# A change to a kernel

A Trainium2 kernel in raw Bass. Each change is traced through the code before it is run; then its result is given, and at the end why.

## The inputs

From the reference program:

~~~python
D_MODEL = 2048
BATCH = 1
SEQ = 128
DEPTH = 1
DEC_BATCH = 1
DEC_SEQ = 256
PAST_LEN = 128
GRID_W = 64
HEAD_DIM = 128
D_MIX = D_MODEL
D_ATTN = D_MIX // 2
D_CONV = D_MIX - D_ATTN
N_HEADS = D_ATTN // HEAD_DIM
N_KV_HEADS = 2
GQA_GROUP = N_HEADS // N_KV_HEADS
D_KV = N_KV_HEADS * HEAD_DIM
CONV_WIDTH = 3
N_EXPERTS = 16
EC_CAPACITY_FACTOR = 2
D_FF_EXPERT = D_MODEL // 2
Q_BLOCK = 128
ROPE_THETA = 10000.0
RMS_EPS = 1e-6
D_IN_PROJ = D_ATTN + 2 * D_KV + 3 * D_CONV
N_MOD = 6
kernel_name = "hybrid_attn_shortconv_ec_moe_dit_step"
_drawn_inputs = setup_inputs
def setup_inputs(seed: int = 0) -> dict:
    key = jax.random.key(seed)
    ks = jax.random.split(key, 24)
    f32 = jnp.float32
    nrm = lambda k, shape, s: jax.random.normal(k, shape, f32) * s
    d_in_s = D_MODEL ** -0.5
    return {
        "x_prompt": nrm(ks[0], (BATCH, SEQ, D_MODEL), 1.0),
        "x_sample": nrm(ks[1], (DEC_BATCH, DEC_SEQ, D_MODEL), 1.0),
        "cache_k": nrm(ks[2], (DEC_BATCH, DEPTH, PAST_LEN, N_KV_HEADS, HEAD_DIM), 1.0),
        "cache_v": nrm(ks[3], (DEC_BATCH, DEPTH, PAST_LEN, N_KV_HEADS, HEAD_DIM), 1.0),
        "c": nrm(ks[4], (DEC_BATCH, D_MODEL), 1.0),
        "c_ctx": nrm(ks[5], (D_MODEL,), 1.0),
        "w_ada": nrm(ks[6], (DEPTH, D_MODEL, N_MOD * D_MODEL), 0.5 * d_in_s),
        "b_ada": nrm(ks[7], (DEPTH, N_MOD * D_MODEL), 0.02),
        "g_norm1": 1.0 + nrm(ks[8], (DEPTH, D_MODEL), 0.02),
        "w_in": nrm(ks[9], (DEPTH, D_MODEL, D_IN_PROJ), d_in_s),
        "g_q": 1.0 + nrm(ks[10], (DEPTH, HEAD_DIM), 0.02),
        "g_k": 1.0 + nrm(ks[11], (DEPTH, HEAD_DIM), 0.02),
        "conv_w": nrm(ks[12], (DEPTH, CONV_WIDTH, D_CONV), CONV_WIDTH ** -0.5),
        "g_attn_out": 1.0 + nrm(ks[13], (DEPTH, D_ATTN), 0.02),
        "g_conv_out": 1.0 + nrm(ks[14], (DEPTH, D_CONV), 0.02),
        "w_out": nrm(ks[15], (DEPTH, D_MIX, D_MODEL), D_MIX ** -0.5),
        "g_norm2": 1.0 + nrm(ks[16], (DEPTH, D_MODEL), 0.02),
        "w_router": nrm(ks[17], (DEPTH, D_MODEL, N_EXPERTS), d_in_s),
        "w_gate": nrm(ks[18], (DEPTH, N_EXPERTS, D_MODEL, D_FF_EXPERT), d_in_s),
        "w_up": nrm(ks[19], (DEPTH, N_EXPERTS, D_MODEL, D_FF_EXPERT), d_in_s),
        "w_down": nrm(ks[20], (DEPTH, N_EXPERTS, D_FF_EXPERT, D_MODEL), D_FF_EXPERT ** -0.5),
    }
def setup_inputs(seed=0):
    import zlib
    import numpy as np
    out = dict(_drawn_inputs(seed))
    spreads = {}
    factors = {'g_norm1': 2.997, 'g_q': 8.0, 'g_attn_out': 8.0, 'g_conv_out': 8.0, 'g_norm2': 8.0}
    for name, (base, spread) in spreads.items():
        noise = np.random.default_rng([zlib.crc32(name.encode()), seed]).standard_normal(out[name].shape)
        drawn = base * np.exp(spread * noise) if base else spread * noise
        out[name] = __import__('jax').numpy.asarray(drawn.astype(out[name].dtype))
    for name, factor in factors.items():
        out[name] = (out[name] * factor).astype(out[name].dtype)
    return out
~~~

## The kernel

This version passes the check below. Parts that the changes do not touch are left out, as marked.

~~~python
from contextlib import ExitStack
import numpy as np
import concourse.bass as bass
from concourse import mybir
F32 = mybir.dt.float32
F32R = mybir.dt.float32r
ALU = mybir.AluOpType
ACT = mybir.ActivationFunctionType
AX_X = mybir.AxisListType.X
P = 128
D = 2048
KC = D // P
T_CTX, T_LAT = 128, 256
T = T_CTX + T_LAT
NT = T // P
HD = 128
# ... lines 17 to 22 left out
D_KV = NKV * HD
N_MOD = 6
NE = 16
FF = D // 2
FC = FF // P
CAP_CTX, CAP_LAT = 2 * T_CTX // NE, 2 * T_LAT // NE
CAP = CAP_CTX + CAP_LAT
PAIRS = NE // 2
ES = 64
PW = 2 * ES
assert CAP <= ES
GRID_W = 64
EPS = 1e-6
SCALE = HD ** -0.5
SLOT = 4096
BLK = 512
UC = 256
UNIT = 8 * UC
RAW = 3
PARTS = 2
BANK = 512
COLS = [(0, T_CTX), (T_CTX, T)]
# ... lines 45 to 51 stand in the diff
PIECE_ENDS = [KC, 2 * KC, 2 * KC + KC // 2]
PIECE_SEM = [k % A_BUFS for k in range(KC)] + [k % B_BUFS for k in range(KC)] + 2 * [7, 8, 0, 1]
PIECE_FREE = [max(k - A_BUFS + 1, 0) for k in range(KC)] + [9, 10, 11, 12, 13, 14, 15, 16, 16] + [KC + k - B_BUFS + 1 for k in range(B_BUFS, KC)] + \
    [24, 25, 26, 28] + list(range(33, 37))
START_LOADS = [*range(12), "u0", *range(12, 19), "u1", *range(19, 24), "u2", *range(24, 28), "u3", *range(28, 34), "u4", 34, 35, "u5", 36, 37, "u6", 38, 39, "u7"]
PIECES_AT = {(0, 2): [16, 17], (1, 2): [18, 19, 20], (2, 2): [21, 22], (3, 2): [23, 24, 25], (4, 2): [26, 27, 28, 29], (5, 0): [30, 31],
# ... lines 58 to 61 left out
CTX_UNITS = NH // 2
# ... lines 63 to 65 left out
C_OFF = C_IOTA + ES
# ... lines 67 to 72 left out
WIDE = RING // 2
LAST = PER_PAIR * (PAIRS - 1)
FIRST_BANKS = [1, 2, 5, 6]
LAST_MATS = [("g", 0), ("u", 0), ("g", 1), ("u", 1)]
TAIL = [(0, 512), (512, 512), (1024, 512), (1536, 256), (1792, 256)]
TAIL_BANKS = [2, 3]
SEND_BANKS = [[4, 5, 6], [7, 0, 1]]
# ... lines 80 to 84 left out
WIDE_AT = [4, 0, 2, 6]
FIRST_LOADS = [4, 5, 6, 0, 1, 2, 3, 7]
HALF_FIRST = WIDE
ROWS_BANKS = [7, 1, 2, 5, 6]
def build(nc, x_prompt, x_sample, cache_k, cache_v, c, c_ctx, w_ada, b_ada, g_norm1, w_in, g_q, g_k, conv_w,
          g_attn_out, g_conv_out, w_out, g_norm2, w_router, w_gate, w_up, w_down, consts,
          y_prompt, y_sample, state_k, state_v):
    with ExitStack() as ctx:
        def sb(name, shape):
            return ctx.enter_context(nc.sbuf_tensor(name, shape, F32))
        def sem(name):
            return ctx.enter_context(nc.semaphore(name))
# ... lines 97 to 124 left out
        h2_rows = x_rows
# ... lines 126 to 129 left out
        at = [0]
# ... lines 131 to 147 left out
        at[0] = cu_at = KC * T - 3 * T
# ... lines 149 to 172 left out
        sq2, ssum2 = sq, ssum[0]
        ident = sb("ident", [P, P])
        iota_off = sb("iota", [P, ES + 1])
        iota, rank_off = iota_off[:, 0:ES], iota_off[:, ES:ES + 1]
# ... lines 177 to 179 left out
        ones = early[:, 32 * KC + KC * NE:32 * KC + KC * NE + P]
        rope = early[:, 32 * KC + KC * NE + P:]
        pick = early[:, 0:6 * ES]
# ... lines 183 to 193 left out
        perm_raw = sb("perm_raw", [P, 4 * KC]).rearrange("p (m n k) -> p m n k", m=2, n=2)
# ... lines 195 to 200 left out
        xs = moe_piece(KC * PW).rearrange("p (k s) -> p k s", k=KC)
# ... lines 202 to 208 left out
        slotP, affP = moe_piece(6 * PAIRS), moe_piece(6 * PAIRS)
# ... lines 210 to 220 left out
        RT = 64
        aff2 = rt[:, T:T + 2 * RT].rearrange("p (h e) -> p h e", h=2)
        work, mask, rank = (rt[0:RT, T + 2 * RT + n * T_LAT:T + 2 * RT + (n + 1) * T_LAT] for n in range(3))
# ... lines 224 to 226 left out
        top8 = rt[0:RT, small_at + 96:small_at + 104]
        rstd2 = stat[:, 20:20 + NT]
        psum = ctx.enter_context(nc.psum_tensor("psum", [P, 8, BANK], F32))
        bank = [psum[:, i, :] for i in range(8)]
# ... lines 231 to 243 left out
        moe_used, half_used = sem("moe_used"), sem("half_used")
        vec_turned, vec_ready, cond_ready = sem("vec_turned"), sem("vec_ready"), sem("cond_ready")
        x_turned, x_out_dve, x_out_act = sem("x_turned"), sem("x_out_dve"), sem("x_out_act")
        sq_ready, sq_added, sums_done = sem("sq_ready"), sem("sq_added"), sem("sums_done")
        var_ready, std_ready, inv_ready = sem("var_ready"), sem("std_ready"), sem("inv_ready")
# ... lines 249 to 254 left out
        prob_turned, probT_ready, o_done, o_out = sem("prob_turned"), sem("probT_ready"), sem("o_done"), sem("o_out")
        osq_ready, osq_added = sem("osq_ready"), sem("osq_added")
        csq_ready, csq_added = sem("csq_ready"), sem("csq_added")
        mix_ready = sem("mix_ready")
        out_acc, x1_ready = sem("out_acc"), sem("x1_ready")
        sq2_ready, sq2_added = sem("sq2_ready"), sem("sq2_added")
# ... lines 261 to 268 stand in the diff
        y_out, y_last, sent, added = sem("y_out"), sem("y_last"), sem("sent"), sem("added")
        last_out = sem("last_out")
        res_turned, res_out, g2_set, g2_turned, g2_out = sem("res_turned"), sem("res_out"), sem("g2_set"), sem("g2_turned"), sem("g2_out")
        y_hi_ready, y_lo_ready = sem("y_hi_ready"), sem("y_lo_ready")
        tail_y, tail_hi = sem("tail_y"), sem("tail_hi")
        y_scaled, row_sent, row_added = sem("y_scaled"), sem("row_sent"), sem("row_added")
# ... lines 275 to 286 left out
        U_OUT = 2 * D // UC
        U_ALL = U_QKV + U_CONV + U_OUT
        OUT_UNITS = [(0, 0), (1, 0), (0, 1), (1, 1)] + [(b, half) for b in range(2, U_OUT // 2) for half in range(2)]
        DRAINED = [[], [], [0], [1, 2], [3]] + [[s - 1] for s in range(5, U_OUT + 1)]
        def tail_slot(b, e):
            width = TAIL[b][1]
            flat = ring[:, WIDE_AT[min(b, WIDE - 1)]:WIDE_AT[min(b, WIDE - 1)] + 2, :].rearrange("p s n -> p (s n)")
            at = e * FC * width + (SLOT if b == WIDE else 0)
            return flat[:, at:at + FC * width].rearrange("p (f n) -> p f n", f=FC)
        class Chain:
            def __init__(self, eng, s):
                self.eng, self.s, self.n = eng, s, 0
            def link(self, ins):
                self.n += 1
                ins.then_inc(self.s, 1)
                self.eng.wait_ge(self.s, self.n)
        block = ctx.enter_context(nc.Block())
        @block.sync
        def _(sp):
            for n in range(NT):
                src = x_prompt[0] if n == 0 else x_sample[0, (n - 1) * P:n * P, :]
                sp.dma_start(x_rows[:, n, :], src).then_inc(x_in[n], 16)
            def piece_load(n):
# ... lines 310 to 313 left out
                if b < 2:
                    src = ada_rows[ks[0] * P:(ks[0] + 1) * P, 0:2 * D].rearrange("p (m n) -> p m n", m=2)[:, :, col:col + width]
                    sp.dma_start(piece_buf(n).rearrange("p (m n) -> p m n", m=2), src).then_inc(piece_in[PIECE_SEM[n]], 16)
                else:
                    for m in range(2):
                        src = ada_rows[ks[0] * P:(ks[-1] + 1) * P, m * D + col:m * D + col + width].rearrange("(k p) n -> p k n", p=P)
                        dst = piece_buf(n)[:, m * len(ks) * width:(m + 1) * len(ks) * width]
                        sp.dma_start(dst.rearrange("p (k n) -> p k n", n=width), src).then_inc(piece_in[PIECE_SEM[n]], 16)
# ... lines 322 to 356 left out
            def expert_load(pair, q, sub=None, mats=MATS):
                what, e = mats[q // 2]
                part, slot = q % 2, WIDE_AT[q % WIDE]
                if what == "d":
                    src = down_rows[bass.ds(pair * 2 * FF + e * FF + part * BLK, BLK), :].rearrange("(p j) n -> p j n", j=4)
                else:
                    src = (gate_rows if what == "g" else up_rows)[bass.ds(pair * 2 * D + e * D + part * 1024, 1024), :]\
                        .rearrange("(p k) n -> p k n", k=8)
                rows = src.shape[1]
                dst = ring[:, slot:slot + 2, :].rearrange("p s n -> p (s n)").rearrange("p (k n) -> p k n", k=rows)
                lo, hi = (0, rows) if sub is None else (sub * rows // 2, (sub + 1) * rows // 2)
                sp.dma_start(dst[:, lo:hi, :], src[:, lo:hi, :]).then_inc(moe_landed[q % WIDE], 16)
            def tail_load(b, half, e):
                col, width = TAIL[b]
                first = (PAIRS - 1) * 2 * FF + e * FF + half * BLK
                src = down_rows[first:first + BLK, col:col + width].rearrange("(p j) n -> p j n", j=4)
                sp.dma_start(tail_slot(b, e)[:, 4 * half:4 * half + 4, :], src).then_inc(tail_landed[b][half], 16)
            sp.wait_ge(unit_used, U_QKV + U_CONV)
            def first_load(slot):
                q = WIDE_AT.index(slot // 2 * 2)
                src = (up_rows if slot % 2 else gate_rows)[q // 2 * 1024:(q // 2 + 1) * 1024, :].rearrange("(p k) n -> p k n", k=8)
                dst = ring[:, slot, :].rearrange("p (k n) -> p k n", k=4)
                sp.dma_start(dst, src[:, q % 2 * 4:q % 2 * 4 + 4, :]).then_inc(moe_landed[q], 16)
            for slot in FIRST_LOADS:
# ... lines 381 to 388 left out
                if slot == 3:
                    sp.wait_ge(sums_done, 4)
                first_load(slot)
            for j in range(HALF_FIRST):
                sp.wait_ge(half_used, j + 1)
# ... lines 394 to 418 left out
        def _(pool):
            nc.gpsimd.memset(ones, 1.0).then_inc(ada_free, 1)
            nc.gpsimd.memset(cond, 0.0).then_inc(ada_free, 1)
            pool.wait_ge(w_used, len(PIECES))
            def ada_load(m, k, j):
                pool.wait_ge(ada_free, k + (KC * (m - 2) + 1))
                pool.dma_start(ada_buf[j], ada_rows[bass.ds(k * P, P), m * D:(m + 1) * D]).then_inc(ada_landed[j], 16)
# ... lines 426 to 434 left out
        def _(pe):
            def mm(out, lhsT, rhs, start, stop):
                return nc.tensor.matmul(out, lhsT, rhs, start=start, stop=stop, skip_group_check=True)
            pe.wait_ge(ident_in, 16)
            def turn_groups(groups, src, banks, done, free):
                for g in groups:
                    free(g)
                    for j in range(4):
                        last = nc.tensor.transpose(banks[g % len(banks)][:, j * P:(j + 1) * P], src(g, j), ident[:, :])
                    last.then_inc(done, 1)
# ... lines 445 to 453 left out
            nc.tensor.transpose(bank[2][:, 0:N_MOD * KC], bias_rows, ident[0:N_MOD * KC, 0:N_MOD * KC]).then_inc(vec_turned, 1)
# ... lines 455 to 463 left out
            def piece(n):
# ... lines 465 to 467 left out
                for kk, k in enumerate(ks):
                    for j in range(4):
                        at = (j // 2 * len(ks) + kk) * width + j % 2 * width // 2
# ... lines 471 to 477 left out
            for n in range(PIECE_ENDS[0]):
                piece(n)
                if n == KC // 2 - 1:
                    pe.wait_ge(ada_free, 2)
                    pe.wait_ge(sq_added, KC)
                    mm(bank[3][:, 0:T], ones, ssum1, True, True).then_inc(sums_done, 1)
            turn_start(0)
            def event(n):
                m, k = 2 + n // (KC + 1), n % (KC + 1)
                if k < KC:
                    t = KC * (m - 2) + k
                    if k == 0 and m > 2:
                        pe.wait_ge(mod_read, m - 2)
                    pe.wait_ge(ada_landed[t % 2], 16 * (t // 2 + 1))
                    ada(bank[0], k, ada_buf[t % 2], k == 0).then_inc(ada_free, 1)
                else:
                    pe.wait_ge(mod_rows_out, m - 1)
                    turn_mod(bank[0], mod_rows[0])
# ... lines 496 to 596 left out
            for s in range(U_CONV):
# ... lines 598 to 618 left out
                if s == ATT_END:
                    pe.wait_ge(osq_added, ATT_UNITS)
                    mm(bank[3][:, 0:T], ones, ssum[0], True, True).then_inc(sums_done, 1)
# ... lines 622 to 625 left out
            for n in range(4):
# ... lines 627 to 629 left out
                for j in range(2):
# ... lines 631 to 637 left out
                    if n == 0 and j == 0:
                        pe.wait_ge(csq_added, CCH)
                        mm(bank[4][:, 0:T], ones, ssum[1], True, True).then_inc(sums_done, 1)
            def out_half(b, half):
                u = U_QKV + U_CONV + 2 * b + half
                pe.wait_ge(lo_ready, u + 1)
                for j in range(2):
# ... lines 645 to 652 left out
                    if j == 0 and n < EVENTS_FRONT:
                        event(n)
            def router(chunks):
                for k in chunks:
                    j = 32 * (k % 4)
                    pe.wait_ge(x1_ready, k + 1)
                    for n, (lo, hi) in enumerate(COLS):
                        last = mm(bank[5 + n][j:j + NE, lo:hi], wr_gain3[n][:, k, :], xT[:, k, lo:hi], k < 4, k >= KC - 4)
                return last
            for b in range(2, U_OUT // 2):
                out_half(b, 0)
                if b == 6:
                    pe.wait_ge(router_ready, 1)
                    mm(bank[4][:, 0:NT * NE], ones, shift_sum.rearrange("p t e -> p (t e)"), True, True)
                    router(range(0, 10))
                if b == 7:
                    router(range(10, 14))
# ... lines 670 to 684 stand in the diff
            last.then_inc(logits_turned, 1)
            event(EVENTS_FRONT)
            rows_banks = [bank[n] for n in ROWS_BANKS]
            def rows_free(g):
                if g >= len(rows_banks):
# ... lines 690 to 713 stand in the diff
                    gather_quarter(q)
# ... lines 715 to 723 stand in the diff
                                  xs[:, k, e * ES:(e + 1) * ES], ring[:, slot + at, off:off + BLK], k == 0, k == KC - 1)
                return last
            def down(slot, e, part):
                for j in range(4):
                    rows = actT[:, j * P + part * ES:j * P + (part + 1) * ES]
                    for c in range(4):
                        row = ES * (c % 2 ^ e)
                        off = j % 2 * D + c * BLK
                        last = mm(bank[2 + c // 2][row:row + ES, :], rows, ring[:, slot + j // 2, off:off + BLK],
                                  part == 0 and j == 0, part == 1 and j == 3)
                return last
            def down_tail(b, out):
                width = TAIL[b][1]
                for f in range(FC):
                    if f % 4 == 0:
                        pe.wait_ge(tail_landed[b][f // 4], 32)
                    for e, rows in enumerate((actT, actT1)):
                        o = (f % 4) * P + (f // 4) * ES
                        last = mm(out[ES * e:ES * e + ES, 0:width], rows[:, o:o + ES], tail_slot(b, e)[:, f, :], f == 0, f == FC - 1)
                return last
            def turn_act(i, e, wait=True):
                pe.wait_ge(act_ready, 2 * i + (e + 1))
                for j in range(4):
                    last = nc.tensor.transpose(bank[4][:, j * P:(j + 1) * P], act[:, j * P:(j + 1) * P], ident[:, :])
# ... lines 748 to 754 left out
            def turn_res(groups):
                turn_groups(groups, rows_src, [bank[n] for n in RES_BANKS], res_turned, res_free)
            def send_rows(sends):
                for n in sends:
# ... lines 759 to 762 left out
                    rows = pickT[c % 2][:, t * P:(t + 1) * P]
                    mm(bank[ROW_BANKS[n]][:, :], rows, row_block(y_hi, c), True, False)
                    mm(bank[ROW_BANKS[n]][:, :], rows, row_block(y_lo, c), False, True).then_inc(row_sent, 1)
            def landed(i, q):
                pe.wait_ge(moe_landed[q % WIDE], 48 * i + 16 * (q // WIDE + 3))
            def turn_give(i, variants=2):
                pe.wait_ge(give_ready, i + 1)
                for n in range(variants):
                    for t in range(NT):
# ... lines 772 to 783 stand in the diff
                        pe.wait_ge(mod_rows_out, N_MOD - 2)
                        turn_mod(bank[2], act)
                    up_or_gate(WIDE_AT[q], "u", 0, q // 2, q % 2, 3, 1).then_inc(moe_used, 1)
            def round_of(i, first=False, last_pair=False, turns_res=False):
                mats = LAST_MATS if last_pair else MATS
                if first:
# ... lines 790 to 793 left out
                for q in range(WIDE if first else 0, 2 * len(mats)):
                    what, e = mats[q // 2]
                    part, slot = q % 2, WIDE_AT[q % WIDE]
                    if part == 0 and what == "g":
                        if e == 0:
                            pe.wait_ge(xs_ready, 4 * i + 4)
                        pe.wait_ge(sil_ready, 2 * i + e)
                    if part == 0 and what == "u":
                        pe.wait_ge(act_ready, 2 * i + e)
                    if part == 0 and what == "d":
                        if e == 1:
                            gather(i + 1)
                            pe.wait_ge(xs_ready, 4 * i + 5)
# ... lines 807 to 825 left out
                    if turns_res and q == 10:
                        pe.wait_ge(xs_ready, 4 * i + 8)
# ... lines 828 to 852 left out
            def send_last(b):
                first, width = TAIL[b]
# ... lines 855 to 859 left out
                for t in range(NT):
                    out, rows = bank[SEND_BANKS[b % 2][t]][:, 0:width], pickT[0][:, t * P:(t + 1) * P]
                    mm(out, rows, y_hi[:, first:first + width], True, False)
                    mm(out, rows, y_lo[:, first:first + width], False, True).then_inc(sent, 1)
            pe.wait_ge(rows_out, 12)
            pe.wait_ge(pick_ready, 1)
# ... lines 866 to 876 left out
        def _(act_e):
            a = act_e
            def copy(out, in_):
                return nc.scalar.activation(out, in_, ACT.Copy)
            a.dma_start(ident[:, :], consts[:, C_ID:C_ID + P]).then_inc(ident_in, 16)
            for src, row, n in ((c, V_C, 16), (c_ctx.rearrange("(a d) -> a d", a=1), V_CTX, 16), (g_norm1, V_G1, 16),
                                (g_norm2, V_G2, 16), (g_attn_out, V_GA, AC), (g_conv_out, V_GC, CCH)):
                a.dma_start(vec_rows[row:row + n, :], src[0].rearrange("(k p) -> k p", p=P)).then_inc(small_in, 16)
# ... lines 885 to 887 left out
            a.dma_start(iota_off[:, :], consts[:, C_IOTA:C_IOTA + ES + 1]).then_inc(small_in, 16)
            for g in range(1, 12, 2):
                a.wait_ge(x_turned, g + 1)
                t, kk = g // 4, g % 4 * 4
# ... lines 892 to 903 left out
            roots = [0]
            def root(ap):
                roots[0] += 1
                a.wait_ge(var_ready, roots[0])
                nc.scalar.activation(ap, ap, ACT.Sqrt).then_inc(std_ready, 1)
# ... lines 909 to 940 left out
            a.dma_start(perm_vec[:, 0:2, :].rearrange("p m (a b) -> p m a b", a=2),
                        b_ada[0, 3 * D:5 * D].rearrange("(m a p b) -> p m a b", m=2, a=2, p=P)).then_inc(vecs_in, 16)
# ... lines 943 to 967 left out
            for s in range(U_CONV + 1):
# ... lines 969 to 987 left out
                if 0 <= n < ATT_UNITS:
# ... lines 989 to 991 left out
                    for i in range(2):
                        src = bank[3][:, i * P:(i + 1) * P] if n < CTX_UNITS else bank[3 + i][:, 0:3 * P]
# ... lines 994 to 1035 left out
            def sq2_chunk(c):
                a.wait_ge(x1_ready, c + 1)
                if c >= 2:
                    a.wait_ge(sq2_added, c - 1)
                nc.scalar.activation(sq2[c % 2], xT[:, c, :], ACT.Square).then_inc(sq2_ready, 1)
# ... lines 1041 to 1045 left out
            a.wait_ge(logits_done, 1)
            copy(lg_parts[:, 0:T_CTX], bank[5][:, 0:T_CTX]).then_inc(logits_out, 1)
            root(rstd2)
            def rows_copy_out(groups):
                for g in groups:
                    a.wait_ge(rows_turned, g + 1)
                    part, half = g // NT // 2, g // NT % 2
                    nc.scalar.activation(h2_rows[:, g % NT, part * 1024:(part + 1) * 1024].rearrange("p (a b) -> p a b", a=8)[:, :, 64 * half:64 * half + 64],
                                         bank[ROWS_BANKS[g % len(ROWS_BANKS)]][:, :].rearrange("p (b a) -> p a b", a=8), ACT.Copy,
                                         scale=rstd2[:, g % NT:g % NT + 1]).then_inc(rows_out, 1)
            a.wait_ge(shifted, 1)
            nc.scalar.activation(lg, lg, ACT.Exp).then_inc(exp2_done, 1)
            a.wait_ge(inv_ready, 1)
            rows_copy_out(range(12))
            def silu(i, e, first):
                if first and e == 0:
                    a.wait_ge(half_used, WIDE)
# ... lines 1063 to 1102 left out
            for b, (first, width) in enumerate(TAIL):
                a.wait_ge(tail_y, b + 1)
                copy(y_hi[:, first:first + width], y_all[:, first:first + width]).then_inc(tail_hi, 1)
        @block.vector
        def _(v):
            ch = Chain(v, dve_chain)
            tt, ts, stt = nc.vector.tensor_tensor, nc.vector.tensor_scalar, nc.vector.scalar_tensor_tensor
            copy = nc.vector.tensor_copy
            for g in range(0, 12, 2):
                v.wait_ge(x_turned, g + 1)
                t, kk = g // 4, g % 4 * 4
# ... lines 1114 to 1118 left out
            for k in range(KC):
# ... lines 1120 to 1122 left out
                else:
                    v.wait_ge(sq_added, k)
                    tt(ssum1, ssum1, sq1[k % 2], ALU.add).then_inc(sq_added, 1)
            roots = [0]
            def invert_root(out, sums, n, done=None):
                roots[0] += 1
                ts(out, sums, 1.0 / n, EPS, ALU.mult, ALU.add).then_inc(var_ready, 1)
                v.wait_ge(std_ready, roots[0])
                if done is None:
                    ch.link(nc.vector.reciprocal(out, out))
                else:
                    nc.vector.reciprocal(out, out).then_inc(done, 1)
                    v.wait_ge(done, 1)
            v.wait_ge(sums_done, 1)
# ... lines 1137 to 1144 left out
            def mod_out(m):
                v.wait_ge(mod_turned, m - 1)
                src = bank[2 if m == N_MOD - 1 else 0][:, :].rearrange("p (c j n) -> p j c n", c=4, j=4)
                four = [P, 4, 4, 2]
# ... lines 1149 to 1152 left out
            def gains(which, scale_m, row, chunks, done):
                lo, hi = chunks
                stt(gain[:, which, lo:hi, :], mod3[:, scale_m * KC + lo:scale_m * KC + hi, :], 1.0,
                    vecT[:, row + lo:row + hi].unsqueeze(2).to_broadcast([P, hi - lo, 2]), ALU.add, ALU.mult).then_inc(gains_ready, 1)
                v.wait_ge(gains_ready, done)
# ... lines 1158 to 1161 left out
            def h_block(b, first, more):
# ... lines 1163 to 1168 left out
                src = bank[7][:, 0:width // 2].rearrange("p (i j c) -> p j i c", i=half, j=4)
                for m in range(2):
                    at = m * KC + first_k
# ... lines 1172 to 1176 left out
                for k in range(first_k, end_k, 2):
                    if k + 2 < end_k:
                        h_even(k + 2)
                    for kk in (k, k + 1):
                        v.wait_ge(h_hi, kk + 1)
                        tt(hp[:, 1, kk, :], xhatT[:, kk, :], hp[:, 0, kk, :].bitcast(F32), ALU.subtract).then_inc(h_parts_ready, 1)
# ... lines 1183 to 1194 left out
            def prep(b):
                src, g0 = (q_rows[:, :, b * UC:(b + 1) * UC], 0) if b < 4 else (kv_rows[:, :, 0:D_KV], HD)
                rows = src.rearrange("p t (h d) -> p t h d", d=HD)
# ... lines 1198 to 1201 left out
                squares = tmp[:, 0:NT * UC].rearrange("p (t h d) -> p t h d", t=NT, d=HD)
                sums = stat[:, 0:2 * NT]
# ... lines 1204 to 1209 left out
                four = [P, NT - 1, 2, 32]
# ... lines 1211 to 1249 left out
            def conv_chunk(b, j):
                src = bank[1 + j][:, 0:T]
# ... lines 1252 to 1255 left out
                if b % 3 == 0:
                    copy(cu[:, j, :], src).then_inc(conv_out, 1)
                elif b % 3 == 1:
                    v.wait_ge(conv_out, 2 * b + j - 1)
                    tt(cu[:, j, :], src, cu[:, j, :], ALU.mult).then_inc(conv_out, 1)
                else:
                    m = b // 3 * 2 + j
                    tt(mixT[:, AC + m, :], src, cv, ALU.mult).then_inc(conv_out, 1)
                    if j == 0:
                        taps(m + 1)
            def csq_add(m):
# ... lines 1267 to 1269 left out
                else:
                    v.wait_ge(csq_added, m)
                    tt(ssum[1], ssum[1], sq[1], ALU.add).then_inc(csq_added, 1)
# ... lines 1273 to 1280 left out
            for s in range(U_CONV + 1):
# ... lines 1282 to 1288 left out
                if 0 <= n < ATT_UNITS:
# ... lines 1290 to 1296 left out
                    ts(stat[:, 12:14], stat[:, 10:12], -SCALE, None, ALU.mult).then_inc(max_ready, 1)
# ... lines 1298 to 1310 left out
                if 0 <= n < ATT_UNITS:
# ... lines 1312 to 1317 left out
                    if n == 0:
                        tt(ssum[0][:, 0:P], sq[0][:, 0:P], sq[0][:, P:2 * P], ALU.add).then_inc(osq_added, 1)
                    elif n < CTX_UNITS:
                        v.wait_ge(osq_added, n)
                        ch.link(tt(sq[0][:, 0:P], sq[0][:, 0:P], sq[0][:, P:2 * P], ALU.add))
                        tt(ssum[0][:, 0:P], ssum[0][:, 0:P], sq[0][:, 0:P], ALU.add).then_inc(osq_added, 1)
                    elif n == CTX_UNITS:
                        copy(ssum[0][:, P:T], sq[0][:, P:T]).then_inc(osq_added, 1)
                    else:
                        v.wait_ge(osq_added, n)
                        tt(ssum[0][:, P:T], ssum[0][:, P:T], sq[0][:, P:T], ALU.add).then_inc(osq_added, 1)
# ... lines 1329 to 1331 left out
                if s == ATT_END + 1:
                    v.wait_ge(sums_done, 2)
# ... lines 1334 to 1345 left out
            v.wait_ge(sums_done, 3)
# ... lines 1347 to 1356 left out
            def x1_chunk(c):
# ... lines 1358 to 1361 left out
                src = bank[FIRST_BANKS[c] if c < 4 else 1 + c % 2]
                for n, (lo, hi) in enumerate(COLS):
                    last = stt(xT[:, c, lo:hi], src[:, lo:hi], mod3[:, 2 * KC + c, n:n + 1], xT[:, c, lo:hi],
                               ALU.mult, ALU.add)
                last.then_inc(x1_ready, 1)
            def sq2_add(c):
                v.wait_ge(sq2_ready, c + 1)
                if c:
                    v.wait_ge(sq2_added, c)
                tt(ssum2, ssum2, sq2[c % 2], ALU.add).then_inc(sq2_added, 1)
            def router():
                gains(1, 4, V_G2, (0, KC), len(BLOCKS) + 1)
                v.wait_ge(wr_in, 16)
                v.wait_ge(perm_moved, 16 * 16)
                v.wait_ge(vecs_in, 32)
                for m in range(2):
                    last = tt(perm_raw[:, m, :, :], perm_raw[:, m, :, :], perm_vec[:, m, :].unsqueeze(1).to_broadcast([P, 2, KC]), ALU.add)
                ch.link(last)
                stt(perm_raw[:, 1, :, :], perm_raw[:, 1, :, :], 1.0, perm_vec[:, 2, :].unsqueeze(1).to_broadcast([P, 2, KC]),
                    ALU.add, ALU.mult).then_inc(perm_ready, 1)
                for n in range(2):
                    tt(wr_gain3[n], wr, gain[:, 1, :, n:n + 1].to_broadcast([P, KC, NE]), ALU.mult)
                for n in range(2):
                    ch.link(tt(shift_prod.rearrange("p (k e) -> p k e", k=KC), wr,
                               mod3[:, 3 * KC:4 * KC, n:n + 1].to_broadcast([P, KC, NE]), ALU.mult))
# ... lines 1387 to 1392 stand in the diff
                if 1 < s < U_OUT - 1:
                    lo_part(U_QKV + U_CONV + s + 1)
                for c in DRAINED[s]:
                    if c % 2 == 0:
                        x1_chunk(c)
                for c in DRAINED[s - 1]:
                    if c < KC - 2:
                        sq2_add(c)
                if s == 6:
                    router()
# ... lines 1403 to 1413 stand in the diff
            tt(lg, lg, r_small[:, 0:3].unsqueeze(2).to_broadcast(by_token), ALU.subtract).then_inc(shifted, 1)
            v.wait_ge(exp2_done, 1)
            ch.link(nc.vector.tensor_reduce(r_small[:, 3:6], lg, AX_X, ALU.add))
            ch.link(nc.vector.reciprocal(r_small[:, 6:9], r_small[:, 3:6]))
            v.wait_ge(padded, 1)
            tt(aff2[:, 0:2, 0:NE], lg[:, 1:NT, :], r_small[:, 7:9].unsqueeze(2).to_broadcast([P, 2, NE]), ALU.mult)
            tt(aff2[:, 0, 2 * NE:3 * NE], lg[:, 0, :], r_small[:, 6:7].to_broadcast([P, NE]), ALU.mult).then_inc(aff_ready, 1)
            v.wait_ge(aff_ready, 1)
            def by_pair(ap):
                return ap[:, 0:6 * PAIRS].rearrange("p (i t e) -> p t i e", t=NT, e=2)
            def from_tiles(out, tiles):
                copy(by_pair(out)[:, 1:NT], tiles[:, :, 0:NE].rearrange("p t (i e) -> p t i e", e=2))
# ... lines 1426 to 1446 stand in the diff
                tt(give[:, :, 0:2 * ES].rearrange("p t (e s) -> p t e s", e=2), by_tile,
                   aff.unsqueeze(3).to_broadcast([P, NT, 2, ES]), ALU.mult)
                last = tt(give[:, :, 2 * ES:], by_tile[:, :, 0, :], aff[:, :, 0:1].to_broadcast([P, NT, ES]), ALU.mult)
                last.then_inc(give_ready, 1)
            def xs_out(i, quarters):
                v.wait_ge(perm_ready, 1)
                for q in quarters:
                    v.wait_ge(gathered, 4 * i + (q + 1))
                    src = bank[4 + q][:, :].rearrange("p (k e s) -> p k e s", k=4, e=2)
                    dst = xs[:, 4 * q:4 * q + 4, :].rearrange("p k (e s) -> p k e s", e=2)
                    for n, (lo, hi) in enumerate(((0, CAP_CTX), (CAP_CTX, ES))):
                        scale = perm_raw[:, 1, n, 4 * q:4 * q + 4].unsqueeze(2).unsqueeze(3).to_broadcast([P, 4, 2, hi - lo])
# ... lines 1459 to 1467 stand in the diff
                               ALU.mult, ALU.add)
                last.then_inc(added, 1)
            def product(i, e, done):
                v.wait_ge(sil_ready, 2 * i + (e + 1))
                v.wait_ge(moe_used, PER_PAIR * i + done)
                by_row = act.rearrange("p (a b) -> p a b", a=4)
                tt(by_row, bank[1][:, :].rearrange("p (b a) -> p a b", a=4), by_row, ALU.mult).then_inc(act_ready, 1)
            def weights_by_slot(i, n, out):
                v.wait_ge(give_turned, 2 * i + (n + 1))
                nc.vector.tensor_reduce(out, bank[2 + n][:, 0:T], AX_X, ALU.add)
                ts(pickT[n][:, :], bank[2 + n][:, 0:T], 0.0, None, ALU.is_gt).then_inc(giveT_ready, 1)
            def round_of(i, first=False, by_slot=False):
                for e in range(2):
                    product(i, e, 4 if e == 0 else 10)
                    if e == 0:
                        if not first:
                            for k in range(KC):
                                v.wait_ge(sent, 16 * i + (k - 15))
                                add(k, 4 + k % 4)
# ... lines 1487 to 1489 left out
                        v.wait_ge(give_turned, 2 * i + 2)
                        make(i + 1)
                    else:
                        xs_out(i + 1, range(3))
                    v.wait_ge(act_turned, 2 * i + (e + 1))
# ... lines 1495 to 1504 stand in the diff
            mod_out(N_MOD - 1)
            round_of(0, first=True)
            with v.Fori(1, PAIRS - 2) as i:
                round_of(i)
            round_of(PAIRS - 2, by_slot=True)
            v.wait_ge(res_turned, 12)
            by_set = g2_cols.rearrange("p k (e s) -> p k e s", e=2)
            for n, (lo, hi) in enumerate(((0, CAP_CTX), (CAP_CTX, ES))):
                last = copy(by_set[:, :, :, lo:hi], mod3[:, 5 * KC:6 * KC, n].unsqueeze(2).unsqueeze(3).to_broadcast([P, KC, 2, hi - lo]))
            last.then_inc(g2_set, 1)
            v.wait_ge(y_out, 2 * PAIRS - 2)
            for c in range(4):
                v.wait_ge(g2_out, c + 1)
                rows = row_block(y_all, c)
                tt(rows, rows, g2_slots[:, c * BLK:(c + 1) * BLK], ALU.mult).then_inc(y_scaled, 1)
# ... lines 1520 to 1522 left out
            def add_rows(sends):
                for n in sends:
                    c, t = ROW_SENDS[n]
                    v.wait_ge(row_sent, n + 1)
                    rows = y_rows[:, t, c * BLK:(c + 1) * BLK]
                    tt(rows, bank[ROW_BANKS[n]][:, :], rows, ALU.add).then_inc(row_added, 1)
# ... lines 1529 to 1538 left out
            def y_tail(b):
                first, width = TAIL[b]
                v.wait_ge(moe_used, LAST + 2 * len(LAST_MATS) + b + 1)
                cols = slice(first, first + width)
                stt(y_all[:, cols], bank[TAIL_BANKS[b % 2]][:, 0:width], slot_aff_last, g2_slots[:, cols], ALU.mult, ALU.mult).then_inc(tail_y, 1)
                v.wait_ge(tail_hi, b + 1)
                tt(y_lo[:, cols], y_all[:, cols], y_hi[:, cols].bitcast(F32), ALU.subtract).then_inc(y_last, 1)
            def result(b):
                first, width = TAIL[b]
                for t in range(NT):
                    v.wait_ge(sent, 16 * (PAIRS - 2) + NT * b + t + 1)
                    rows = y_rows[:, t, first:first + width]
                    tt(rows, bank[SEND_BANKS[b % 2][t]][:, 0:width], rows, ALU.add).then_inc(last_out, 1)
# ... lines 1552 to 1556 left out
def constants():
# ... lines 1558 to 1564 left out
    for n in range(T_LAT // P):
        rows = ang[n * P:(n + 1) * P]
# ... lines 1567 to 1589 left out
~~~

## The check

Each version is built for the chip and then run in the instruction-level simulator with its race detector on. The run must end, and the outputs must be finite and agree with the reference within bounds. A version can fail by a data race, a semaphore race, a deadlock, NaN or inf, wrong values, a read of memory that it has not written, or a refusal by the build. The simulator fills memory that was never written with NaN and refuses most reads of bytes that still belong to an earlier tile.

## Change 1, to the kernel above

~~~diff
--- before.py
+++ after.py
@@ -45,7 +45,7 @@
 EVENTS = 4 * (KC + 1)
 EVENTS_CONV = EVENTS - 13
 EVENT_GAP = (21, 1)
-EVENTS_FRONT = EVENTS - 4
+EVENTS_FRONT = EVENTS - 3
 BLOCKS = [(0, 768), (768, 768), (1536, 512)]
 A_BUFS, B_BUFS = 8, 9
 PIECES = [(0, (k,)) for k in range(KC)] + [(1, (k,)) for k in range(KC)] + [(2, (2 * n, 2 * n + 1)) for n in range(KC // 2)]
@@ -261,8 +261,9 @@
         vecs_in, perm_moved, perm_ready, padded = sem("vecs_in"), sem("perm_moved"), sem("perm_ready"), sem("padded")
         router_ready = sem("router_ready")
         logits_done, logits_out, logits_turned, shifted, exp2_done, aff_ready = sem("logits_done"), sem("logits_out"), sem("logits_turned"), sem("shifted"), sem("exp2_done"), sem("aff_ready")
-        aff_turned, rank_ready, rank_turned, routed = sem("aff_turned"), sem("rank_ready"), sem("rank_turned"), sem("routed")
+        aff_turned, rank_ready, rank_turned = sem("aff_turned"), sem("rank_ready"), sem("rank_turned")
         rows_turned, rows_out = sem("rows_turned"), sem("rows_out")
+        first_gathered, first_xs = sem("first_gathered"), sem("first_xs")
         pick_ready, gathered, xs_ready, xs_scaled = sem("pick_ready"), sem("gathered"), sem("xs_ready"), sem("xs_scaled")
         give_ready, give_turned, giveT_ready = sem("give_ready"), sem("give_turned"), sem("giveT_ready")
         sil_ready, act_ready, act_turned, actT_ready = sem("sil_ready"), sem("act_ready"), sem("act_turned"), sem("actT_ready")
@@ -670,15 +671,14 @@
                 out_half(b, 1)
             def sums(squares, n):
                 for t in range(NT):
-                    last = mm(bank[4][:, 64 + t:65 + t], squares[:, t * P:(t + 1) * P], ones[:, 0:1], n == 0 and t == 0, n == 2)
+                    last = mm(bank[4][:, 64 + t:65 + t], squares[:, t * P:(t + 1) * P], ones[:, 0:1], n == 0 and t == 0, n == 1)
                 return last
-            pe.wait_ge(sq2_added, KC - 2)
+            router(range(14, KC - 1))
+            pe.wait_ge(sq2_added, KC - 1)
             sums(ssum2, 0)
-            pe.wait_ge(sq2_ready, KC - 1)
-            sums(sq2[0], 1)
-            router(range(14, KC)).then_inc(logits_done, 1)
+            router(range(KC - 1, KC)).then_inc(logits_done, 1)
             pe.wait_ge(sq2_ready, KC)
-            sums(sq2[1], 2).then_inc(sums_done, 1)
+            sums(sq2[1], 1).then_inc(sums_done, 1)
             pe.wait_ge(logits_out, 2)
             for t in range(NT):
                 last = nc.tensor.transpose(bank[3][:, t * P:(t + 1) * P], lg_parts[:, t * P:(t + 1) * P], ident[:, :])
@@ -690,24 +690,27 @@
                     pe.wait_ge(rows_out, g - len(rows_banks) + 1)
             def rows_src(g, j):
                 return xT[:, g // NT * 4 + j, g % NT * P:(g % NT + 1) * P]
-            turn_groups(range(5), rows_src, rows_banks, rows_turned, rows_free)
+            turn_groups(range(3), rows_src, rows_banks, rows_turned, rows_free)
             pe.wait_ge(aff_ready, 1)
             for h in range(2):
                 last = nc.tensor.transpose(bank[3][0:RT, h * P:(h + 1) * P], aff2[:, h, :], ident[:, :])
             last.then_inc(aff_turned, 1)
-            turn_groups(range(5, 12), rows_src, rows_banks, rows_turned, rows_free)
+            turn_groups(range(3, 12), rows_src, rows_banks, rows_turned, rows_free)
+            event(EVENTS_FRONT + 1)
+            pe.wait_ge(rows_out, 8)
             pe.wait_ge(rank_ready, 1)
             for h in range(2):
-                last = nc.tensor.transpose(bank[4][:, P + h * RT:P + (h + 1) * RT], rank[:, h * P:(h + 1) * P], ident[0:RT, 0:RT])
+                last = nc.tensor.transpose(bank[2][:, h * RT:(h + 1) * RT], rank[:, h * P:(h + 1) * P], ident[0:RT, 0:RT])
             last.then_inc(rank_turned, 1)
-            event(EVENTS_FRONT + 1)
-            def gather_quarter(q):
-                for kk in range(4):
+            def gather_rows(out, q, kks):
+                for kk in kks:
                     k = 4 * q + kk
                     for t in range(NT):
-                        last = mm(bank[4 + q][:, kk * PW:(kk + 1) * PW], h2_rows[:, t, k * P:(k + 1) * P],
+                        last = mm(out[:, kk * PW:(kk + 1) * PW], h2_rows[:, t, k * P:(k + 1) * P],
                                   pick[:, t * PW:(t + 1) * PW], t == 0, t == NT - 1)
-                last.then_inc(gathered, 1)
+                return last
+            def gather_quarter(q):
+                gather_rows(bank[4 + q], q, range(4)).then_inc(gathered, 1)
             def gather(i):
                 pe.wait_ge(pick_ready, i + 1)
                 for q in range(4):
@@ -715,9 +718,11 @@
             def send_chunk(k, b):
                 n, o = k // 4 % 2, k // 8 * BLK + k % 4 * P
                 mm(bank[b][:, 0:T], y_sb[n][:, o:o + P], giveT[n], True, True).then_inc(sent, 1)
-            def up_or_gate(slot, what, e, part, sub, gate_bank, at):
+            def up_or_gate(slot, what, e, part, sub, gate_bank, at, rows_ready=None):
                 for kk in range(4 * sub, 4 * sub + 4):
                     k = 8 * part + kk
+                    if rows_ready:
+                        rows_ready(kk)
                     for half in range(2):
                         off = kk % 4 * FF + half * BLK
                         last = mm(bank[gate_bank if what == "g" else 1][ES * half:ES * half + ES, :],
@@ -772,12 +777,18 @@
                         last = nc.tensor.transpose(bank[2 + n][:, t * P:(t + 1) * P], give[:, t, n * ES:n * ES + P], ident[:, :])
                     last.then_inc(give_turned, 1)
             def first_quarters():
-                gather_quarter(0)
-                event(EVENTS_FRONT + 2)
+                gather_rows(bank[4], 0, range(2)).then_inc(first_gathered, 1)
+                gather_rows(bank[1], 0, range(2, 4)).then_inc(gathered, 1)
+                def first_ready(kk):
+                    if kk == 0:
+                        pe.wait_ge(first_xs, 1)
+                    if kk == 2:
+                        pe.wait_ge(xs_ready, 1)
                 for q in range(WIDE):
-                    pe.wait_ge(xs_ready, q + 1)
+                    if q:
+                        pe.wait_ge(xs_ready, q + 1)
                     pe.wait_ge(moe_landed[q], 32)
-                    up_or_gate(WIDE_AT[q], "g", 0, q // 2, q % 2, 3, 0).then_inc(half_used, 1)
+                    up_or_gate(WIDE_AT[q], "g", 0, q // 2, q % 2, 3, 0, first_ready if q == 0 else None).then_inc(half_used, 1)
                     if q + 1 < WIDE:
                         gather_quarter(q + 1)
                     if q == 0:
@@ -1387,6 +1398,8 @@
                     ch.link(nc.vector.tensor_reduce(shift_sum[:, n, :], shift_prod.rearrange("p (k e) -> p e k", k=KC), AX_X, ALU.add))
                 copy(shift_sum[:, 2, :], shift_sum[:, 1, :]).then_inc(router_ready, 1)
             for s in range(1, U_OUT + 1):
+                if s == U_OUT:
+                    sq2_add(KC - 2)
                 for c in DRAINED[s]:
                     if c % 2:
                         x1_chunk(c)
@@ -1403,11 +1416,15 @@
             v.wait_ge(logits_done, 1)
             copy(lg_parts[:, T_CTX:T], bank[6][:, T_CTX:T]).then_inc(logits_out, 1)
             v.wait_ge(sums_done, 4)
-            invert_root(rstd2, bank[4][:, 64:64 + NT], D, inv_ready)
+            roots[0] += 1
+            ts(rstd2, bank[4][:, 64:64 + NT], 1.0 / D, EPS, ALU.mult, ALU.add).then_inc(var_ready, 1)
             v.wait_ge(logits_turned, 1)
             parts = bank[3][:, 0:T].rearrange("p (t j e) -> p t e j", t=NT, j=4)
             by_token = [P, NT, NE]
             ch.link(nc.vector.tensor_reduce(lg, parts[:, :, 0:NE, :], AX_X, ALU.add))
+            v.wait_ge(std_ready, roots[0])
+            nc.vector.reciprocal(rstd2, rstd2).then_inc(inv_ready, 1)
+            v.wait_ge(inv_ready, 1)
             ch.link(tt(lg, lg, rstd2.unsqueeze(2).to_broadcast(by_token), ALU.mult))
             ch.link(tt(lg, lg, bank[4][:, 0:NT * NE].rearrange("p (t e) -> p t e", t=NT), ALU.add))
             ch.link(nc.vector.tensor_reduce(r_small[:, 0:3], lg, AX_X, ALU.max))
@@ -1426,21 +1443,30 @@
                 return copy(by_pair(out)[:, 0], tiles[:, 0, 2 * NE:3 * NE].rearrange("p (i e) -> p i e", e=2))
             ch.link(from_tiles(affP, aff2))
             v.wait_ge(aff_turned, 1)
-            ch.link(copy(work, bank[3][0:RT, 0:T_LAT]))
+            left = bank[3][0:RT, 0:T_LAT]
             for cap, rows in ((CAP_CTX, RT), (CAP_LAT - CAP_CTX, NE)):
                 for _ in range(cap // 8):
-                    ch.link(nc.vector.max(top8[0:rows], work[0:rows]))
-                    ch.link(nc.vector.match_replace(work[0:rows], top8[0:rows], work[0:rows], -1.0))
+                    ch.link(nc.vector.max(top8[0:rows], left[0:rows]))
+                    ch.link(nc.vector.match_replace(work[0:rows], top8[0:rows], left[0:rows], -1.0))
+                    left = work
             ch.link(ts(mask, work, 0.0, None, ALU.is_lt))
             ch.link(nc.vector.tensor_tensor_scan(rank, mask, mask, 0.0, ALU.add, ALU.bypass))
             stt(rank, rank, rank_off[0:RT], mask, ALU.add, ALU.mult).then_inc(rank_ready, 1)
             v.wait_ge(rank_turned, 1)
-            from_tiles(slotP, bank[4][:, P:P + 2 * RT].rearrange("p (h e) -> p h e", h=2)).then_inc(routed, 1)
-            def make(i):
-                six = [P, 6, ES]
-                pick3 = pick.rearrange("p (a s) -> p a s", a=6)
-                tt(pick3, slotP[:, bass.ds(6 * i, 6)].unsqueeze(2).to_broadcast(six),
-                   iota.unsqueeze(1).to_broadcast(six), ALU.is_equal).then_inc(pick_ready, 1)
+            slots = bank[2][:, 0:2 * RT].rearrange("p (h e) -> p h e", h=2)
+            def make(i, first=False):
+                if first:
+                    by_set = pick.rearrange("p (t e s) -> p t e s", t=NT, e=2)
+                    four = [P, NT - 1, 2, ES]
+                    tt(by_set[:, 0], slots[:, 0, 2 * NE:2 * NE + 2].unsqueeze(2).to_broadcast([P, 2, ES]),
+                       iota.unsqueeze(1).to_broadcast([P, 2, ES]), ALU.is_equal)
+                    tt(by_set[:, 1:NT], slots[:, :, 0:2].unsqueeze(3).to_broadcast(four),
+                       iota.unsqueeze(1).unsqueeze(1).to_broadcast(four), ALU.is_equal).then_inc(pick_ready, 1)
+                else:
+                    six = [P, 6, ES]
+                    pick3 = pick.rearrange("p (a s) -> p a s", a=6)
+                    tt(pick3, slotP[:, bass.ds(6 * i, 6)].unsqueeze(2).to_broadcast(six),
+                       iota.unsqueeze(1).to_broadcast(six), ALU.is_equal).then_inc(pick_ready, 1)
                 v.wait_ge(pick_ready, i + 1)
                 aff = affP[:, bass.ds(6 * i, 6)].rearrange("p (t e) -> p t e", e=2)
                 by_tile = pick.rearrange("p (t e s) -> p t e s", t=NT, e=2)
@@ -1459,9 +1485,22 @@
                         tt(dst[:, :, :, lo:hi], src[:, :, :, lo:hi], scale, ALU.mult).then_inc(xs_scaled, 1)
                     for n, (lo, hi) in enumerate(((0, CAP_CTX), (CAP_CTX, ES))):
                         shift = perm_raw[:, 0, n, 4 * q:4 * q + 4].unsqueeze(2).unsqueeze(3).to_broadcast([P, 4, 2, hi - lo])
-                        v.wait_ge(xs_scaled, 8 * i + (2 * q + n + 1))
+                        v.wait_ge(xs_scaled, 8 * i + (2 * q + n - 1))
                         last = tt(dst[:, :, :, lo:hi], dst[:, :, :, lo:hi], shift, ALU.add)
                     last.then_inc(xs_ready, 1)
+            def first_rows(gathered_in, kks, done):
+                lo_k, hi_k = kks[0], kks[-1] + 1
+                v.wait_ge(perm_ready, 1)
+                v.wait_ge(done, 1)
+                src = gathered_in[:, :].rearrange("p (k e s) -> p k e s", k=4, e=2)
+                dst = xs[:, 0:4, :].rearrange("p k (e s) -> p k e s", e=2)
+                for what, op in ((1, ALU.mult), (0, ALU.add)):
+                    for n, (lo, hi) in enumerate(((0, CAP_CTX), (CAP_CTX, ES))):
+                        vec = perm_raw[:, what, n, lo_k:hi_k].unsqueeze(2).unsqueeze(3).to_broadcast([P, hi_k - lo_k, 2, hi - lo])
+                        last = tt(dst[:, lo_k:hi_k, :, lo:hi], (src if what else dst)[:, lo_k:hi_k, :, lo:hi], vec, op)
+                    if what:
+                        ch.link(last)
+                return last
             def add(k, b):
                 for n, (lo, hi) in enumerate(COLS):
                     last = stt(xT[:, k, lo:hi], bank[b][:, lo:hi], mod3[:, 5 * KC + k, n:n + 1], xT[:, k, lo:hi],
@@ -1495,10 +1534,11 @@
                     copy(actT, bank[4][:, :]).then_inc(actT_ready, 1)
                     if e:
                         xs_out(i + 1, range(3, 4))
-            v.wait_ge(routed, 1)
             v.wait_ge(rows_out, 12)
-            make(0)
-            xs_out(0, range(1))
+            make(0, first=True)
+            first_rows(bank[4], range(2), first_gathered).then_inc(first_xs, 1)
+            first_rows(bank[1], range(2, 4), gathered).then_inc(xs_ready, 1)
+            ch.link(from_tiles(slotP, slots))
             v.wait_ge(ada_free, 2 + 64)
             copy(act, bank[0][:, :]).then_inc(mod_rows_out, 1)
             xs_out(0, range(1, 4))
~~~

### Trace

1. Hunks in order.
   - `EVENTS_FRONT` goes from EVENTS-4 to EVENTS-3, which is 64 to 65.
   - Semaphore `routed` goes; `first_gathered` and `first_xs` are new.
   - `sums` (bank 4, columns 64..66) has two passes instead of three, and the router chunks 14 and 15 are split around it.
   - Row groups are split 3/9 instead of 5/7. The rank transposes move from bank 4 to bank 2 behind `rows_out` 8, and event 66 moves before them.
   - `gather_rows` is new, and `up_or_gate` gets a `rows_ready` callback.
   - `first_quarters` puts half of quarter 0 in bank 4 and half in bank 1.
   - DVE adds `sq2_add(KC - 2)` at s=16 and defers the wait on `std_ready`.
   - Top-k reads bank 3 first; `make(first)` reads PSUM slots; the `xs_scaled` wait drops by 2; `first_rows` is new; the `slotP` copy comes later.

2. Events. EVENTS = 4*17 = 68. The tail now runs `event(65)` and `event(66)`; event 67 is the explicit `turn_mod(bank[2], act)`. Event 64 has m=5, k=13, and must come from `if j == 0 and n < EVENTS_FRONT`. The line that sets n is left out. There are 12 halves with this test, and from EVENTS_CONV = 55 only ten are needed for 55..64. Event 66 is t=63; its load waits `ada_free` 15+48+1 = 64, reached by two memsets plus t=0..61. No cycle arises, and the DVE wait for 2+64 = 66 is met by t=63.

3. Does `sums` still cover all chunks? U_OUT = 16, DRAINED[15] = [14], DRAINED[16] = [15]. At s=15 DVE does `x1_chunk(14)` and `sq2_add(13)`, so `sq2_added` = 14. At s=16 `sq2_add(14)` waits `sq2_ready` 15 and `sq2_added` 14, then makes 15. The later test `c < KC - 2` skips 14, so nothing is added twice. PE waits 15, reads `ssum2`, then waits `sq2_ready` 16 and adds `sq2[1]`, chunk 15. All sixteen chunks are in.

4. Could step 3 deadlock? ACT's `sq2_chunk(14)` waits `x1_ready` 15 and `sq2_added` 13, both met before s=16 on DVE. Chunk 15's square waits `sq2_added` 14. The ACT call sites are left out, but the printed waits form no cycle. `router(range(14, 15))` waits `x1_ready` 15; the matmuls feeding chunk 15 stand earlier on PE.

5. Bank 4 flags. Only n==0, t==0 sets start. The Trainium skill's PSUM page says a first matmul clears bits over the whole bank, not data, so columns 65 and 66 overwrite at n==0 and all three accumulate at n==1. The shift sums in columns 0..47 keep their data.

6. The deferred root. `roots[0] += 1` keeps the count, `ts` increments `var_ready`, ACT roots in place and increments `std_ready`, and DVE waits that before `reciprocal`. In between DVE waits `logits_turned`, which needs `logits_out` 2. ACT's logits copy precedes its root, so both engines advance. `v.wait_ge(inv_ready, 1)` precedes the first use of `rstd2`.

7. Top-k. `left` is bank[3][0:64, 0:256]. On trip one `max` reads PSUM and `match_replace` writes all 64 rows of `work`; then `left = work`. Trip two uses 64 rows, and the latter two trips 16 rows. `work` is therefore fully written before `mask`. The PSUM page exempts the match-replace pair from the one-PSUM-input limit, and here `top8` is SBUF anyway. Gate matmuls enter bank 3 far later, after `first_xs`.

8. Bank 2 for rank. ROWS_BANKS = [7, 1, 2, 5, 6]; bank 2 holds groups 2 and 7, so ACT leaves it at `rows_out` 8. PE waits exactly 8. Groups 8..11 use banks 5, 6, 7 and 1, so the ACT copies that may still run do not collide. Moving the split from 5 to 3 keeps group order; group 11 waits `rows_out` 7, and ACT's copies do not need the rank.

9. Who next writes bank 2? `turn_mod(bank[2], act)` follows `mod_rows_out` 4. DVE increments that on `copy(act, ...)`, which stands after `ch.link(from_tiles(slotP, slots))`. The link waits for the second copy, and the queue is FIFO, so every slot read ends before PE writes.

10. `make(0, first=True)`. `slots` is [128, 2, 64]. Context columns 32:34 go to set 0; columns 0:2 of both tiles go to sets 1 and 2. `by_pair` maps i=0 to the same six values in t, e order. `iota` is SBUF, so each op has one PSUM input. `pick_ready` sits on the second op. The later `make(1)` reads `slotP` after its linked copy; the affinities come from `affP`, already linked.

11. Quarter 0. PE has waited `rows_out` 12 and `pick_ready` 1 in the printed lines before the rounds; bank 1's last reader was group 11, the twelfth copy. k=0,1 go to bank 4 columns 0..255 with `first_gathered`; k=2,3 go to bank 1 columns 256..511 with `gathered` 1. DVE reads bank 4 while PE writes bank 1, which are different banks. `first_rows` slices k 0:2 and 2:4 with matching columns. Its mults are linked before the adds, scale is `what`=1 and shift `what`=0, as in `xs_out`.

12. Consumer of quarter 0. At q=0 kk runs 0..3; kk=0 waits `first_xs`, kk=2 waits `xs_ready` 1. Gate reads of xs k 0,1 overlap writes of k 2,3, which are disjoint bytes. The first "u" matmul starts bank 1 after `xs_ready` 1, when DVE's bank 1 reads are over. Is there a cycle between PE and DVE here? Both gathers are issued before any wait on xs, so DVE is always fed.

13. Counts. `xs_scaled` gains nothing from `first_rows`. For i=0, q=1 the waits are 1 and 2, with increments 1 and 2; q=3 ends at 6. For i=1, q=0 they are 8-1 = 7 and 8, made by the next two increments. The -1 is exact through the loop. `gathered` stays four per pair, and `xs_ready` is 1 after quarter 0 as before.

14. `routed` was waited only by DVE in the printed code; left-out lines cannot be checked. `make(0)` now reads the slots in bank 2 behind `rank_turned`, which DVE waits itself, and the `slotP` copy is linked before `make(1)` reads it.

15. Weighing. No step reached a failure. The riskiest new accesses are the bank 1 half-gather, closed by `rows_out` 12 before and `xs_ready` 1 after, and the rank in bank 2, closed by `rows_out` 8 and the `ch.link` ahead of `mod_rows_out`. The left-out index of the out events remains a small doubt. The forecast is that the version passes.

Verdict before the run: it passes the check (chance of passing: 86 in 100).

### Result

The version passed the check. It also gave the right result on a Trainium2 chip.

## Why change 1 passed

A near version failed with a data race:

~~~text
PsumBankConflict: PSUM bank conflict (core 0): DVE READ(psum) and the earlier PE WRITE(psum) both use PSUM bank 4, partitions 0-31, and nothing orders them: the earlier instruction is PE instruction #3119 and engine DVE is only synchronized with PE instructions through #3113.
Prior Instruction I-4123 :  PE Matmult out=[dt.float32@psum_set+2432:[[4096, 128], [1, 128]]] in=[dt.float32@early_set+256:[[1152, 128], [1, 128]], dt.float32@mix_set+4480:[[6144, 128], [1, 128]]] start_tensor_calc=False stop_tensor_calc=True tile_size=(128, 128) tile_position=(0, 0)  update:S[gathered]++1
[cut]
~~~

From that version to this one:

~~~diff
--- before.py
+++ after.py
@@ -698,17 +698,18 @@
             turn_groups(range(3, 12), rows_src, rows_banks, rows_turned, rows_free)
             event(EVENTS_FRONT + 1)
+            pe.wait_ge(rows_out, 8)
             pe.wait_ge(rank_ready, 1)
             for h in range(2):
-                last = nc.tensor.transpose(bank[4][:, P + h * RT:P + (h + 1) * RT], rank[:, h * P:(h + 1) * P], ident[0:RT, 0:RT])
+                last = nc.tensor.transpose(bank[2][:, h * RT:(h + 1) * RT], rank[:, h * P:(h + 1) * P], ident[0:RT, 0:RT])
             last.then_inc(rank_turned, 1)
-            def gather_rows(q, kks):
+            def gather_rows(out, q, kks):
                 for kk in kks:
                     k = 4 * q + kk
                     for t in range(NT):
-                        last = mm(bank[4 + q][:, kk * PW:(kk + 1) * PW], h2_rows[:, t, k * P:(k + 1) * P],
+                        last = mm(out[:, kk * PW:(kk + 1) * PW], h2_rows[:, t, k * P:(k + 1) * P],
                                   pick[:, t * PW:(t + 1) * PW], t == 0, t == NT - 1)
                 return last
             def gather_quarter(q):
-                gather_rows(q, range(4)).then_inc(gathered, 1)
+                gather_rows(bank[4 + q], q, range(4)).then_inc(gathered, 1)
             def gather(i):
                 pe.wait_ge(pick_ready, i + 1)
@@ -777,6 +778,6 @@
                     last.then_inc(give_turned, 1)
             def first_quarters():
-                gather_rows(0, range(2)).then_inc(first_gathered, 1)
-                gather_rows(0, range(2, 4)).then_inc(gathered, 1)
+                gather_rows(bank[4], 0, range(2)).then_inc(first_gathered, 1)
+                gather_rows(bank[1], 0, range(2, 4)).then_inc(gathered, 1)
                 def first_ready(kk):
                     if kk == 0:
@@ -1453,5 +1454,5 @@
             stt(rank, rank, rank_off[0:RT], mask, ALU.add, ALU.mult).then_inc(rank_ready, 1)
             v.wait_ge(rank_turned, 1)
-            slots = bank[4][:, P:P + 2 * RT].rearrange("p (h e) -> p h e", h=2)
+            slots = bank[2][:, 0:2 * RT].rearrange("p (h e) -> p h e", h=2)
             def make(i, first=False):
                 if first:
@@ -1488,9 +1489,9 @@
                         last = tt(dst[:, :, :, lo:hi], dst[:, :, :, lo:hi], shift, ALU.add)
                     last.then_inc(xs_ready, 1)
-            def first_rows(kks, done):
+            def first_rows(gathered_in, kks, done):
                 lo_k, hi_k = kks[0], kks[-1] + 1
                 v.wait_ge(perm_ready, 1)
                 v.wait_ge(done, 1)
-                src = bank[4][:, :].rearrange("p (k e s) -> p k e s", k=4, e=2)
+                src = gathered_in[:, :].rearrange("p (k e s) -> p k e s", k=4, e=2)
                 dst = xs[:, 0:4, :].rearrange("p k (e s) -> p k e s", e=2)
                 for what, op in ((1, ALU.mult), (0, ALU.add)):
@@ -1536,6 +1537,6 @@
             v.wait_ge(rows_out, 12)
             make(0, first=True)
-            first_rows(range(2), first_gathered).then_inc(first_xs, 1)
-            first_rows(range(2, 4), gathered).then_inc(xs_ready, 1)
+            first_rows(bank[4], range(2), first_gathered).then_inc(first_xs, 1)
+            first_rows(bank[1], range(2, 4), gathered).then_inc(xs_ready, 1)
             ch.link(from_tiles(slotP, slots))
             v.wait_ge(ada_free, 2 + 64)
~~~

The tightest place is the split quarter 0. After `first_gathered`, DVE starts `first_rows(bank[4], range(2), first_gathered)` while PE still runs the second half-gather. It holds because that half writes another bank: `gather_rows(bank[1], 0, range(2, 4))`. The PSUM page of the Trainium skill gives the rule: two engines may not use one bank and quadrant together, even at disjoint columns.

The near version sent both halves to bank 4. Its message names the PE write at `psum_set+2432`. Bank 4 starts at 2048, so this is column 384, kk=3, and it updates `gathered`. DVE was synchronized through #3113; the six matmuls of kk 2 and 3 end at #3119, so #3113 is the matmul carrying `first_gathered`. The DVE read is thus likely the first `first_rows`.

Bank 1 is free because PE has waited `rows_out` 12, the copy of group 11. The first up matmul writes bank 1 only after `xs_ready` 1.

The near version also kept the slots in bank 4, columns 128..255, which kk=1 overwrites before `from_tiles(slotP, slots)` (not run that far). Here they sit in bank 2 until the linked copy, ahead of `mod_rows_out`.

The trace in hindsight. The forecast was right. Step 11 decided it: "DVE reads bank 4 while PE writes bank 1, which are different banks" is exactly what the near version lacked; step 12 closed bank 1's next writer, and steps 8 and 9 the rank in bank 2. Recounted: events 65 and 66, `sq2_added` 15, `rows_out` 8, `xs_scaled` 1 to 6 and then 7, 8. Step 2 rested on the left-out line that sets n, step 4 on left-out ACT call sites and step 14 on unseen uses of `routed`; the passing run settles these doubts for this build.

To carry over. When a PSUM result is split so that its reader starts on the first part early, check that the parts still being written lie in another bank or quadrant, and that the earlier readers and next writer there are ordered by waits.
